# PEER expert dot products on the vector engine in two half-row passes, with renumbered progress counts

A Trainium2 kernel in raw Bass, reviewed for correctness before it was run.

## The reference

~~~python
import jax, jax.numpy as jnp
from jax import lax
import numpy as np
D_MODEL = 2048
BATCH = 1
SEQ = 256
DEPTH = 1
HEAD_DIM = 128
N_ATT_HEADS = 8
N_KV_GROUPS = 2
HEADS_PER_GROUP = N_ATT_HEADS // N_KV_GROUPS
ATT_WIDTH = N_ATT_HEADS * HEAD_DIM
KV_WIDTH = N_KV_GROUPS * HEAD_DIM
N_CONV_GROUPS = 8
CONV_WIDTH = N_CONV_GROUPS * HEAD_DIM
MIX_WIDTH = ATT_WIDTH + CONV_WIDTH
N_MIX_GROUPS = N_ATT_HEADS + N_CONV_GROUPS
N_BRANCH = 3
CMP_BLOCK = 32
CMP_STRIDE = 16
CMP_HIDDEN = 512
SLC_BLOCK = 64
N_SELECT = 16
WINDOW = 512
Q_BLOCK = 128
CONV_K = 3
PEER_HEADS = 8
N_KEYS = 128
N_EXPERTS = N_KEYS * N_KEYS
PEER_QDIM = 256
PEER_HALF = PEER_QDIM // 2
PEER_TOPK = 16
TOKEN_CHUNK = 128
ALPHA = (2.0 * DEPTH) ** 0.25
BETA = (8.0 * DEPTH) ** -0.25
LN_EPS = 1e-5
RMS_EPS = 1e-6
NEG_INF = -1e30
FORCE_BONUS = 1e4
SPLIT_SIZES = (ATT_WIDTH, KV_WIDTH, KV_WIDTH, KV_WIDTH, KV_WIDTH, KV_WIDTH, KV_WIDTH,
               N_ATT_HEADS * N_BRANCH, CONV_WIDTH, CONV_WIDTH, CONV_WIDTH)
IN_WIDTH = sum(SPLIT_SIZES)
kernel_name = 'hybrid_nsa_shortconv_peer_deepnorm'
def _layernorm(x, g, b):
    xf = x.astype(jnp.float32)
    mu = xf.mean(-1, keepdims=True)
    var = jnp.square(xf - mu).mean(-1, keepdims=True)
    return ((xf - mu) * lax.rsqrt(var + LN_EPS) * g + b).astype(x.dtype)
def _head_rmsnorm(y, g):
    B, S, _ = y.shape
    yf = y.astype(jnp.float32).reshape(B, S, N_MIX_GROUPS, HEAD_DIM)
    yf = yf * lax.rsqrt(jnp.mean(jnp.square(yf), -1, keepdims=True) + RMS_EPS)
    return (yf.reshape(B, S, MIX_WIDTH) * g).astype(y.dtype)
def _alibi_slopes():
    return 2.0 ** (-8.0 * jnp.arange(1, N_ATT_HEADS + 1, dtype=jnp.float32) / N_ATT_HEADS)
def _compress(kv, pos, w1, b1, w2):
    B, S, G, D = kv.shape
    n_cmp = (S - CMP_BLOCK) // CMP_STRIDE + 1
    idx = jnp.arange(n_cmp)[:, None] * CMP_STRIDE + jnp.arange(CMP_BLOCK)[None, :]
    blocks = kv[:, idx] + pos[None, None, :, None, :]
    blocks = blocks.transpose(0, 1, 3, 2, 4).reshape(B, n_cmp, G, CMP_BLOCK * D)
    return jax.nn.gelu(blocks @ w1 + b1) @ w2
def _nsa(q, k_cmp, v_cmp, k_slc, v_slc, k_win, v_win, gates):
    B, S = q.shape[:2]
    G, R, D = N_KV_GROUPS, HEADS_PER_GROUP, HEAD_DIM
    f32 = jnp.float32
    n_cmp = k_cmp.shape[1]
    n_slc = S // SLC_BLOCK
    n_sel = min(N_SELECT, n_slc)
    n_qb = S // Q_BLOCK
    scale = D ** -0.5
    slopes = _alibi_slopes().reshape(G, R)
    sl5 = slopes[None, :, :, None, None]
    sl6 = slopes[None, :, :, None, None, None]
    q = q.astype(f32)
    k_cmp, v_cmp = k_cmp.astype(f32), v_cmp.astype(f32)
    cmp_pos = jnp.arange(n_cmp, dtype=f32) * CMP_STRIDE + (CMP_BLOCK - 1) / 2.0
    cmp_end = jnp.arange(n_cmp) * CMP_STRIDE + CMP_BLOCK - 1
    ci = jnp.arange(n_cmp, dtype=f32)[:, None] * CMP_STRIDE
    sj = jnp.arange(n_slc, dtype=f32)[None, :] * SLC_BLOCK
    overlap = ((ci < sj + SLC_BLOCK) & (ci + CMP_BLOCK > sj)).astype(f32)
    k_blocks = k_slc.astype(f32).reshape(B, n_slc, SLC_BLOCK, G, D).transpose(0, 3, 1, 2, 4)
    v_blocks = v_slc.astype(f32).reshape(B, n_slc, SLC_BLOCK, G, D).transpose(0, 3, 1, 2, 4)
    k_wpad = jnp.pad(k_win.astype(f32), ((0, 0), (WINDOW, 0), (0, 0), (0, 0)))
    v_wpad = jnp.pad(v_win.astype(f32), ((0, 0), (WINDOW, 0), (0, 0), (0, 0)))
    b_ix = jnp.arange(B)[:, None, None, None]
    g_ix = jnp.arange(G)[None, :, None, None]
    jb = jnp.arange(n_slc)
    def block(nb):
        s0 = nb * Q_BLOCK
        t = s0 + jnp.arange(Q_BLOCK)
        tf = t.astype(f32)
        qb = lax.dynamic_slice_in_dim(q, s0, Q_BLOCK, axis=1).reshape(B, Q_BLOCK, G, R, D) * scale
        gb = lax.dynamic_slice_in_dim(gates, s0, Q_BLOCK, axis=1).reshape(B, Q_BLOCK, G, R, N_BRANCH)
        s = jnp.einsum('bqgrd,bngd->bgrqn', qb, k_cmp) - sl5 * (tf[:, None] - cmp_pos[None, :])
        valid = cmp_end[None, :] <= t[:, None]
        p_cmp = jax.nn.softmax(jnp.where(valid, s, NEG_INF), axis=-1) * valid
        o_cmp = jnp.einsum('bgrqn,bngd->bqgrd', p_cmp, v_cmp)
        imp = jnp.einsum('bgrqn,nj->bgqj', p_cmp, overlap)
        cur = t // SLC_BLOCK
        valid_s = jb[None, :] * SLC_BLOCK <= t[:, None]
        forced = (jb[None, :] == 0) | (jb[None, :] == cur[:, None]) | (jb[None, :] == cur[:, None] - 1)
        score = jnp.where(valid_s, imp + FORCE_BONUS * forced, -1.0)
        _, sel = lax.top_k(score, n_sel)
        kb = k_blocks[b_ix, g_ix, sel]
        vb = v_blocks[b_ix, g_ix, sel]
        pos = sel[..., None] * SLC_BLOCK + jnp.arange(SLC_BLOCK)
        dist = (t[:, None, None] - pos)[:, :, None]
        s = jnp.einsum('bqgrd,bgqkpd->bgrqkp', qb, kb) - sl6 * dist.astype(f32)
        s = jnp.where(dist >= 0, s, NEG_INF)
        p = jax.nn.softmax(s.reshape(B, G, R, Q_BLOCK, n_sel * SLC_BLOCK), axis=-1)
        p = p.reshape(B, G, R, Q_BLOCK, n_sel, SLC_BLOCK)
        o_slc = jnp.einsum('bgrqkp,bgqkpd->bqgrd', p, vb)
        kw = lax.dynamic_slice_in_dim(k_wpad, s0, WINDOW + Q_BLOCK, axis=1)
        vw = lax.dynamic_slice_in_dim(v_wpad, s0, WINDOW + Q_BLOCK, axis=1)
        posw = s0 - WINDOW + jnp.arange(WINDOW + Q_BLOCK)
        dw = t[:, None] - posw[None, :]
        mw = (dw >= 0) & (dw < WINDOW) & (posw[None, :] >= 0)
        s = jnp.einsum('bqgrd,bkgd->bgrqk', qb, kw) - sl5 * dw.astype(f32)
        p = jax.nn.softmax(jnp.where(mw, s, NEG_INF), axis=-1)
        o_win = jnp.einsum('bgrqk,bkgd->bqgrd', p, vw)
        o = gb[..., 0:1] * o_cmp + gb[..., 1:2] * o_slc + gb[..., 2:3] * o_win
        return o.reshape(B, Q_BLOCK, ATT_WIDTH)
    out = lax.map(block, jnp.arange(n_qb))
    return out.transpose(1, 0, 2, 3).reshape(B, S, ATT_WIDTH)
def _short_conv(u, gate_b, gate_c, conv_w):
    y = lax.conv_general_dilated(gate_c * u, conv_w[:, None, :].astype(u.dtype), window_strides=(1,),
                                 padding=[(CONV_K - 1, 0)], dimension_numbers=('NWC', 'WIO', 'NWC'),
                                 feature_group_count=CONV_WIDTH)
    return gate_b * y
def _peer(h, w_query, sub_keys, expert_u, expert_v):
    B, S, D = h.shape
    q = (h @ w_query).reshape(B, S, PEER_HEADS, 2, PEER_HALF).astype(jnp.float32)
    s = jnp.einsum('bshcd,hckd->bshck', q, sub_keys.astype(jnp.float32))
    top_s, top_i = lax.top_k(s, PEER_TOPK)
    cand = top_s[..., 0, :, None] + top_s[..., 1, None, :]
    cand = cand.reshape(B, S, PEER_HEADS, PEER_TOPK * PEER_TOPK)
    best_s, best_i = lax.top_k(cand, PEER_TOPK)
    i1 = jnp.take_along_axis(top_i[..., 0, :], best_i // PEER_TOPK, axis=-1)
    i2 = jnp.take_along_axis(top_i[..., 1, :], best_i % PEER_TOPK, axis=-1)
    eid = i1 * N_KEYS + i2
    g = jax.nn.softmax(best_s, axis=-1).astype(h.dtype)
    n_ch = (B * S) // TOKEN_CHUNK
    hc = h.reshape(n_ch, TOKEN_CHUNK, D)
    ec = eid.reshape(n_ch, TOKEN_CHUNK, PEER_HEADS, PEER_TOPK)
    gc = g.reshape(n_ch, TOKEN_CHUNK, PEER_HEADS, PEER_TOPK)
    def chunk(args):
        hx, e, gw = args
        a = jax.nn.gelu(jnp.einsum('td,thkd->thk', hx, expert_u[e]))
        return jnp.einsum('thk,thkd->td', gw * a, expert_v[e])
    return lax.map(chunk, (hc, ec, gc)).reshape(B, S, D)
def setup_inputs(seed: int = 0) -> dict:
    key = jax.random.key(seed)
    ks = jax.random.split(key, 24)
    L, D = DEPTH, D_MODEL
    nrm = lambda k, shape, sc: jax.random.normal(k, shape, jnp.float32) * sc
    col_scale = np.concatenate([
        np.ones(ATT_WIDTH), np.ones(KV_WIDTH), np.full(KV_WIDTH, BETA), np.ones(KV_WIDTH),
        np.full(KV_WIDTH, BETA), np.ones(KV_WIDTH), np.full(KV_WIDTH, BETA),
        np.ones(N_ATT_HEADS * N_BRANCH), np.full(CONV_WIDTH, BETA), np.ones(CONV_WIDTH),
        np.ones(CONV_WIDTH)]).astype(np.float32)
    return {
        'x': nrm(ks[0], (BATCH, SEQ, D), 1.0),
        'w_in': nrm(ks[1], (L, D, IN_WIDTH), D ** -0.5) * jnp.asarray(col_scale),
        'cmp_k_pos': nrm(ks[2], (L, CMP_BLOCK, HEAD_DIM), 0.1),
        'cmp_k_w1': nrm(ks[3], (L, CMP_BLOCK * HEAD_DIM, CMP_HIDDEN), (CMP_BLOCK * HEAD_DIM) ** -0.5),
        'cmp_k_b1': nrm(ks[4], (L, CMP_HIDDEN), 0.01),
        'cmp_k_w2': nrm(ks[5], (L, CMP_HIDDEN, HEAD_DIM), CMP_HIDDEN ** -0.5),
        'cmp_v_pos': nrm(ks[6], (L, CMP_BLOCK, HEAD_DIM), 0.1),
        'cmp_v_w1': nrm(ks[7], (L, CMP_BLOCK * HEAD_DIM, CMP_HIDDEN), (CMP_BLOCK * HEAD_DIM) ** -0.5),
        'cmp_v_b1': nrm(ks[8], (L, CMP_HIDDEN), 0.01),
        'cmp_v_w2': nrm(ks[9], (L, CMP_HIDDEN, HEAD_DIM), CMP_HIDDEN ** -0.5),
        'conv_w': nrm(ks[10], (L, CONV_K, CONV_WIDTH), 0.5),
        'head_norm_g': 1.0 + nrm(ks[11], (L, MIX_WIDTH), 0.02),
        'w_out': nrm(ks[12], (L, MIX_WIDTH, D), BETA * MIX_WIDTH ** -0.5),
        'ln1_g': 1.0 + nrm(ks[13], (L, D), 0.02),
        'ln1_b': nrm(ks[14], (L, D), 0.01),
        'w_query': nrm(ks[15], (L, D, PEER_HEADS * PEER_QDIM), D ** -0.5),
        'sub_keys': nrm(ks[16], (L, PEER_HEADS, 2, N_KEYS, PEER_HALF), PEER_HALF ** -0.5),
        'expert_u': nrm(ks[17], (L, N_EXPERTS, D), D ** -0.5),
        'expert_v': nrm(ks[18], (L, N_EXPERTS, D), BETA),
        'ln2_g': 1.0 + nrm(ks[19], (L, D), 0.02),
        'ln2_b': nrm(ks[20], (L, D), 0.01),
    }
def reference(x, w_in, cmp_k_pos, cmp_k_w1, cmp_k_b1, cmp_k_w2, cmp_v_pos, cmp_v_w1, cmp_v_b1,
              cmp_v_w2, conv_w, head_norm_g, w_out, ln1_g, ln1_b, w_query, sub_keys, expert_u,
              expert_v, ln2_g, ln2_b):
    B, S, _ = x.shape
    offs = np.cumsum(SPLIT_SIZES)[:-1].tolist()
    for l in range(DEPTH):
        proj = x @ w_in[l]
        q, k_c, v_c, k_s, v_s, k_w, v_w, gate_logits, u, gate_b, gate_c = jnp.split(proj, offs, axis=-1)
        grp = lambda t: t.reshape(B, S, N_KV_GROUPS, HEAD_DIM)
        kc = _compress(grp(k_c), cmp_k_pos[l], cmp_k_w1[l], cmp_k_b1[l], cmp_k_w2[l])
        vc = _compress(grp(v_c), cmp_v_pos[l], cmp_v_w1[l], cmp_v_b1[l], cmp_v_w2[l])
        gates = jax.nn.sigmoid(gate_logits).reshape(B, S, N_ATT_HEADS, N_BRANCH)
        o_att = _nsa(q.reshape(B, S, N_ATT_HEADS, HEAD_DIM), kc, vc, grp(k_s), grp(v_s),
                     grp(k_w), grp(v_w), gates).astype(x.dtype)
        o_conv = _short_conv(u, gate_b, gate_c, conv_w[l])
        mix = _head_rmsnorm(jnp.concatenate([o_att, o_conv], axis=-1), head_norm_g[l])
        h = _layernorm(ALPHA * x + mix @ w_out[l], ln1_g[l], ln1_b[l])
        x = _layernorm(ALPHA * h + _peer(h, w_query[l], sub_keys[l], expert_u[l], expert_v[l]),
                       ln2_g[l], ln2_b[l])
    return x
_drawn_inputs = setup_inputs
def setup_inputs(seed=0):
    import zlib
    import numpy as np
    out = dict(_drawn_inputs(seed))
    spreads = {}
    factors = {'cmp_k_pos': 3.051, 'cmp_k_b1': 31.207, 'cmp_v_b1': 2.96, 'ln2_g': 8.508, 'ln2_b': 16.746}
    for name, (base, spread) in spreads.items():
        noise = np.random.default_rng([zlib.crc32(name.encode()), seed]).standard_normal(out[name].shape)
        drawn = base * np.exp(spread * noise) if base else spread * noise
        out[name] = __import__('jax').numpy.asarray(drawn.astype(out[name].dtype))
    for name, factor in factors.items():
        out[name] = (out[name] * factor).astype(out[name].dtype)
    return out
~~~

## The kernel before

This version passed the check below.

Parts that the change does not touch are left out, as marked.

~~~python
import concourse.bass as bass
from concourse import mybir
F32 = mybir.dt.float32
F32R = mybir.dt.float32r
BF16 = mybir.dt.bfloat16
U32 = mybir.dt.uint32
I32 = mybir.dt.int32
ALU = mybir.AluOpType
ACT = mybir.ActivationFunctionType
AX = mybir.AxisListType
P = 128
D = 2048
SEQ = 256
KC = D // P
HD = 128
NH, NG = 8, 2
R = NH // NG
ATT_W = NH * HD
CONV_W = 1024
KV0 = ATT_W
GATE0 = KV0 + 6 * 256
U0 = GATE0 + 3 * NH
B0 = U0 + CONV_W
C0 = B0 + CONV_W
NCMP = (SEQ - 32) // 16 + 1
CHID = 512
NKEY = 128
TOPK = 16
NU = 16
RU = 8
RU_X = 6
U_WIDE = 126
RV = 7
RV_X = 6
V_WIDE = 90
RX = 2
AHEAD = 4
EARLY_V = 4
PH = 8
V0_PICKS = TOPK * PH
PE_PICKS = V0_PICKS + TOPK
RD = 8
SPLIT = TOPK * NU - 12
HALF = D // 2
FD = 40
FX = 16
FG = FD - FX
ROWS = (NKEY - FD) * NKEY
ROWS_X = (NKEY - FX) * NKEY
X_FIRST = 24
LATE_AT = 112
SUM0_AT = 8
G_TOK = 8
NG_T = P // G_TOK
IDS_AT = {(0, 4): 1, (8, 9): 10, (9, 1): 11, (9, 9): 12, (10, 1): 13, (10, 9): 14, (11, 1): 15}
IDS_AT.update({(n, 1): n + 1 for n in range(1, 9)})
UNIT_AT = {(64 * (n - 3) + 4) // 5 + 4: n for n in range(4, 13)}
# ... lines 58 to 60 left out
HTW = SEQ + 2
TCOL = (slice(0, P), slice(P + 2, SEQ + 2))
JOBS = [(0, (0,)), (1, (0,)), (0, (1,)), (1, (1,))] + [(h, (0, 1)) for h in range(2, PH)]
QBANK = (4, 2)
SBANK = (7, 6)
ALPHA = 2.0 ** 0.25
SCALE = HD ** -0.5
LN_EPS = 1e-5
RMS_EPS = 1e-6
MASKED = 1e30
SLOPES = [2.0 ** (-8.0 * (h + 1) / NH) for h in range(NH)]
RING = 6
TILES = 22
KORD = [[0, 1, 2, 3, 8, 9, 10, 11, 4, 5, 6, 7, 12, 13, 14, 15]] + [list(range(KC))] * 3
def item_table():
# ... lines 76 to 80 left out
    order += [("O", j, i) for j in range(4) for i in range(KC)]
    return order
ORDER = item_table()
ITEM = {key: n for n, key in enumerate(ORDER)}
N_ITEMS = len(ORDER)
def T(t, c):
    return ITEM["T", t, c]
def C(q):
    return ITEM["C", q]
def O(j, i):
    return ITEM["O", j, i]
def done(t):
    return T(t, 7) + 1
def chunk_end(n):
    return T(n // 2, 4 * (n % 2) + 3) + 1 if n < 2 * TILES else O((n - 2 * TILES) // 4, 4 * (n % 4) + 3) + 1
def chunk_loads(n):
    return n // 4 + (n % 4 >= 2)
def key_of(f):
    return NKEY - FX + f if f < FX else NKEY - FD + f - FX
def ring(m, first, wide, at):
    if m < at:
        return m % first, m // first + 1
    slot = m % wide
    return slot, (m - at) // wide + 1 + (at // first if slot < first else 0)
def u_ring(m):
    return ring(m, RU_X, RU, U_WIDE)
def v_ring(m):
    return ring(m, RV_X, RV, V_WIDE)
def kind_of(t):
    return ("c", "c", "K", "V", "Q", "Q", "C", "U", "B", "C", "U", "B", "K", "V", "Q", "Q", "C", "U", "B", "C", "U", "B")[t]
def evicted(t):
    act_tiles = [i for i in range(TILES) if kind_of(i) in "KVQC"]
    dve_tiles = [i for i in range(TILES) if kind_of(i) in "cUB"]
    return ("acc_act", act_tiles.index(t) + 1) if t in act_tiles else ("acc_dve", dve_tiles.index(t) + 1)
TAP_AT = {7: ((8, 2), (8, 3), (8, 4)), 10: ((12, 0), (12, 2), (12, 3)), 17: ((19, 0), (19, 2), (19, 3)),
          20: ((21, 5), (21, 6), (21, 7))}
def build(nc, x, w_in, cmp_k_pos, cmp_k_w1, cmp_k_b1, cmp_k_w2, cmp_v_pos, cmp_v_w1, cmp_v_b1, cmp_v_w2,
          conv_w, head_norm_g, w_out, ln1_g, ln1_b, w_query, sub_keys, expert_u, expert_v, ln2_g, ln2_b, out):
    x_v = x[0].rearrange("(t p) d -> p t d", p=P)
    out_v = out[0].rearrange("(t p) d -> p t d", p=P)
    win_v = w_in[0].rearrange("(k p) c -> p k c", p=P)
    kv_v = w_in[0][:, KV0 + 512:GATE0].rearrange("(k p) (b v g c) -> v g b p k c", p=P, b=2, v=2, g=NG)
    wout_v = w_out[0].rearrange("(k p) c -> p k c", p=P)
    wq_v = w_query[0].rearrange("(k p) c -> p k c", p=P)
    w1_v = [w[0].rearrange("(j p) c -> p j c", p=P) for w in (cmp_k_w1, cmp_v_w1)]
    base = (nc.sbuf_base + 511) // 512 * 512
    top = [base]
    def at(name, shape, dt, offset=None):
        n = 2 if dt is BF16 else 4
        for s in shape[1:]:
# ... lines 131 to 133 left out
        assert offset + n <= nc.sbuf_usable_end, name
        return nc.alloc_sbuf_tensor_at(name, shape, dt, offset=offset)
    K = 1024
    o_act = top[0]
    act_hi = at("act_hi", [P, KC, SEQ], F32R)
    act_lo = at("act_lo", [P, KC, SEQ], F32R)
# ... lines 140 to 146 left out
    top[0] = oc + 128 * K
    xh = at("xh", [P, 2, D], F32, oc + 16 * K)
    mix_hi = at("mix_hi", [P, KC, SEQ], F32R, oc + 32 * K)
    mix_lo = at("mix_lo", [P, KC, SEQ], F32R, oc + 48 * K)
    pos = [oc + 64 * K]
    def tmp(name, shape, dt=F32):
# ... lines 153 to 157 left out
        assert pos[0] <= oc + 112 * K, name
        return t
    kT = [tmp("kT0", [P, 2, SEQ]), kT1]
    v_sb = [tmp("v_sb0", [P, 2, 2, HD]), v_sb1]
# ... lines 162 to 193 left out
    sq = at("sq", [P, 8, SEQ], F32, oc + 108 * K)
    w1_ring = at("w1_ring", [P, 5, 2, CHID], F32, oc + 108 * K)
    blk = at("blk", [P, 32, 30], F32, o_qT)
    blk_hl = at("blk_hl", [P, 2, 32, 64], F32R, oc + 32 * K)
    hraw = at("hraw", [62, 2, CHID], F32, oc + 48 * K)
    hid = at("hid", [32, 2, CHID], F32, oc + 52 * K)
    hidT = at("hidT", [P, 2, 4, 32], F32, oc + 56 * K)
    w2 = at("w2", [P, 2, 4, HD], F32, oc + 58 * K)
    gw_hl = at("gw_hl", [P, KC, 64], F32R, oc + 48 * K)
    gw = at("gw", [P, KC, 24], F32, oc + 52 * K)
    g_raw = at("g_raw", [56, SEQ], F32, oc + 54 * K)
    hT = at("hT", [P, KC, HTW], F32, o_act)
    mixr = at("mixr", [P, KC, P], F32, o_act + 16 * K + 512)
    skeys = at("skeys", [P, 16, P], F32, oc + 64 * K)
    ln_g = at("ln_g", [P, D], F32, oc + 118 * K)
    ln_b = at("ln_b", [P, D], F32, oc + 56 * K)
    hT2 = at("hT2", [P, KC, SEQ], F32, o_act)
    kept = at("kept", [P, TOPK], I32, o_act + 16 * K + 128)
    wide = at("wide", [P, TOPK], F32, o_act + 16 * K + 192)
    w_late = at("w_late", [P, 2, TOPK], F32, o_act + 16 * K + 256)
    uT = at("uT", [P, 2, 4, P], F32, oc + 48 * K)
    wo_ring = at("wo_ring", [P, 4, 4, 512], F32, o_ring)
    wq_ring = [at(f"wq_ring{i}", [P, 4, 4, 512], F32, (oc + 64 * K, oc + 32 * K)[i]) for i in range(2)]
    scores = at("scores", [P, 16, 2, NKEY], F32, oc + 112 * K)
    rpos = [oc + 104 * K]
    def rtmp(name, shape, dt=F32):
        n = 4
        for s in shape[1:]:
            n *= s
        t = at(name, shape, dt, rpos[0])
        rpos[0] += (n + 31) // 32 * 32
        assert rpos[0] <= oc + 112 * K, name
        return t
    rs2 = rtmp("rs2", [P, 2, NKEY])
    t_val = rtmp("t_val", [P, 2, TOPK])
    t_idx = rtmp("t_idx", [P, 2, TOPK], U32)
    t_idf = rtmp("t_idf", [P, 2, TOPK])
    cand = rtmp("cand", [P, 16, 16])
    cand2 = rtmp("cand2", [P, 16, 16])
    b_idx = rtmp("b_idx", [P, TOPK], U32)
    b_ij = rtmp("b_ij", [P, 2, TOPK], U32)
    b_ijf = rtmp("b_ijf", [P, 2, TOPK])
    eq = rtmp("eq", [P, 2, TOPK, 16])
# ... lines 237 to 241 left out
    b_id = at("b_id", [P, 2, NU, TOPK], F32, o_lo + 2 * K)
    u_dot = at("u_dot", [P, NU, TOPK], F32, o_lo + 4 * K)
    gate = at("gate", [P, NU, TOPK], F32, o_lo + 5 * K)
    n_max = at("n_max", [P, NU], F32, o_lo + 6 * K)
# ... lines 246 to 255 left out
    hot1 = at("hot1", [P, 2, G_TOK, FD], F32, o_lo + 9 * K + 512)
    hot2 = at("hot2", [P, 2, G_TOK, NKEY], F32, o_act + 8 * K)
    dense0 = at("dense0", [P, FD, P], F32, oc + 96 * K)
    dense1x = at("dense1x", [P, FX, P], F32, oc + 56 * K)
    dense1g = at("dense1g", [P, FG, P], F32, oc + 116 * K)
    y0 = at("y0", [P, D], F32, oc + 96 * K)
    skT = at("skT", [P, 16, P], F32, oc + 96 * K)
    o_u = o_act + 16 * K + 512
    u_home = [o_u + 16 * K, o_u + 24 * K] + [o_ring + 8 * K * i for i in range(4)] + [o_u, o_u + 8 * K]
    v_home = [oc + 64 * K + 8 * K * i for i in range(4)] + [oc + 32 * K, oc + 40 * K, o_act]
    u_slot = [at(f"u_slot{i}", [P, D], F32, u_home[i]) for i in range(RU)]
    x_slot = [at(f"x_slot{i}", [P, D], F32, o_u + 8 * K * i) for i in range(RX)]
    v_slot = [at(f"v_slot{i}", [P, D], F32, v_home[i]) for i in range(RV)]
# ... lines 269 to 271 left out
    ln2g_sb = at("ln2g_sb", [P, D], F32, oc + 48 * K)
    ln2b_sb = at("ln2b_sb", [P, D], F32, o_act + 8 * K)
    ident = at("ident", [P, P], F32)
    ident_a = at("ident_a", [P, P], F32)
# ... lines 276 to 286 left out
    psum_all = nc.alloc_psum_tensor("psum_all", [P, 8, 512], F32)
    bank = [psum_all[:, i, :] for i in range(8)]
    names = """s_ident s_const s_small s_cw2 s_skeys s_lnrow s_ln2row s_out
# ... lines 290 to 295 left out
        sk_mm sk_ok wq_used q_mm qp_ok gb_mm gb_ok score_mm score_ok
        ids_ok exp_ok dots_done gelu_ok coef_ok diag_ok v_used v_dve eps2_ok var2_ok std2_ok
        ut_mm ut_ok xs_mm xa_ok weigh_ok t0_part part_ok v_scaled v_left pick_mm pick_ok hot_ok key_ok dense_mm dense_ok dense_used t0_sum t1_sum t1_left final_ok""".split()
    S = {n: nc.alloc_semaphore(n) for n in names}
    s_w = [nc.alloc_semaphore(f"s_w{i}") for i in range(4)]
    s_x = [nc.alloc_semaphore(f"s_x{i}") for i in range(4)]
    s_wh = [nc.alloc_semaphore(f"s_wh{i}") for i in range(4)]
    s_w1 = [nc.alloc_semaphore(f"s_w1_{i}") for i in range(5)]
    s_wa = [nc.alloc_semaphore(f"s_wa{i}") for i in range(4)]
    s_wb = [nc.alloc_semaphore(f"s_wb{i}") for i in range(4)]
    s_u = [nc.alloc_semaphore(f"s_u{i}") for i in range(RU)]
    s_xu = [nc.alloc_semaphore(f"s_xu{i}") for i in range(RX)]
    s_v = [nc.alloc_semaphore(f"s_v{i}") for i in range(RV)]
    s_d = [nc.alloc_semaphore(f"s_d{i}") for i in range(RD)]
    def bview(i, *shape):
# ... lines 311 to 314 left out
        if len(shape) == 1:
            return bank[i][:, 0:n]
        return bank[i][:, 0:n].rearrange("p (%s) -> p %s" % (" ".join(names_), " ".join(names_)),
                                         **dict(zip(names_, shape)))
    def raw_item(n):
        key = ORDER[n]
        if key[0] == "C":
            return w1_ring[:, key[1] // 2 % 5, key[1] % 2, :]
        if key[0] == "O":
            return wo_ring[:, key[2] // 4, key[2] % 4, :]
        t, c = key[1:]
        return w_ring[:, (2 * t + c // 4) % 4, 2 * (c % 4):2 * (c % 4) + 2, :].rearrange("p k c -> p (k c)")
    def same_bank_before(n):
        before = [m for m in range(n) if JOBS[m][0] % 2 == JOBS[n][0] % 2]
        return before[-1] + 1 if before else 0
    def gb_count(n):
        return sum(1 for h, ts in JOBS[:n + 1] if 0 in ts)
    def query_done(n):
        h, ts = JOBS[n]
        if h % 2 and 1 in ts:
            return "wq_used", 2 * h + 2
        return "q_mm", sum(1 for g, us in JOBS[:n + 1] if not (g % 2 and 1 in us))
    block_cm = nc.Block()
    block = block_cm.__enter__()
    @block.sync
    def _(sp):
        def load_x(q):
            sp.dma_start(xh[:, :, 512 * q:512 * q + 512], x_v[:, :, 512 * q:512 * q + 512]).then_inc(s_x[q], 16)
        def load_tile(n):
            t, hh = divmod(n, 2)
# ... lines 345 to 348 left out
            if kind in "KV":
                for b in range(2):
                    sp.dma_start(w_ring[:, n % 4, :, 128 * b:128 * b + 128], kv_v["KV".index(kind), g, b][:, rows, :]
                                 ).then_inc(s_w[n % 4], 16)
                return
            col = KV0 + 256 * t if t < 2 else (0, 0, 0, 256, C0, U0, B0, C0 + 256, U0 + 256, B0 + 256)[(t - 2) % 10] + 512 * g
            for m in range(2):
# ... lines 356 to 383 left out
            sp.dma_start(x_slot[i % RX][:, :], expert_u[0][first:first + NKEY, :]).then_inc(s_xu[i % RX], 16)
        sp.wait_ge(S["slot_used"], O(3, 7) + 1)
        load_wq(1, 0)
        load_wq(1, 2)
        sp.wait_ge(S["slot_used"], N_ITEMS)
        sp.dma_start(ln_b[:, :], ln1_b.partition_broadcast(P).rearrange("p a d -> p (a d)")).then_inc(S["s_lnb"], 16)
        load_wq(1, 1)
        sp.wait_ge(S["t1_mm"], 4)
        for i in range(RX):
            load_x_block(i)
        sp.wait_ge(S["h1_ok"], 1)
        load_wq(1, 3)
        for j in range(2, 4):
            for q in range(4):
                sp.wait_ge(S["wq_used"], 4 * (j - 2) + q + 1)
                load_wq(j, q)
        for i in range(RX, FX):
            sp.wait_ge(S["ut_mm"], 4 * (i - RX + 1))
            load_x_block(i)
        for f in range(FD):
            if f < RD:
                sp.wait_ge(S["dots_done"], TOPK * NU - RU + f + 1)
            else:
                sp.wait_ge(S["dense_used"], f - RD + 1)
            first = NKEY * key_of(f)
            sp.dma_start(u_slot[f % RD][:, :], expert_v[0][first:first + NKEY, :]).then_inc(s_d[f % RD], 16)
        sp.wait_ge(S["dots_done"], TOPK * NU)
        for row, src in ((ln2g_sb, ln2_g), (ln2b_sb, ln2_b)):
            sp.dma_start(row[:, :], src.partition_broadcast(P).rearrange("p a d -> p (a d)")
                         ).then_inc(S["s_ln2row"], 16)
        sp.wait_ge(S["final_ok"], 1)
        last = TOPK * NU - 1
        sp.wait_ge(s_v[v_ring(last)[0]], 16 * v_ring(last)[1])
        sp.dma_start(out_v[:, 0, :], y0[:, :]).then_inc(S["s_out"], 16)
        for q in range(4):
            sp.wait_ge(S["final_ok"], q + 2)
            sp.dma_start(out_v[:, 1, 512 * q:512 * q + 512], xh[:, 1, 512 * q:512 * q + 512]).then_inc(S["s_out"], 16)
        sp.wait_ge(S["s_out"], 16 * 5)
    @block.gpsimd
    def _(pool):
        nc.gpsimd.memset(ident[:, :], 0.0)
        pool.drain()
        nc.gpsimd.affine_select(out=ident[:, :], in_=ident[:, :], compare_op=ALU.not_equal, fill=1.0,
                                base=0, pattern=[[-1, P]], channel_multiplier=1).then_inc(S["s_ident"], 1)
        small = [
            (prow[40:72, :], cmp_k_pos[0]),
            (prow[72:104, :], cmp_v_pos[0]),
            (prow[0:24, :], conv_w[0].rearrange("j (b c) -> (j b) c", c=P)),
# ... lines 432 to 437 left out
        for dst, src in small:
            pool.dma_start(dst, src).then_inc(S["s_small"], 16)
        nc.gpsimd.memset(blk_hl[:, :, :, 30:32].bitcast(F32), 0.0)
        nc.gpsimd.memset(gw_hl[:, :, 24:32].bitcast(F32), 0.0)
# ... lines 442 to 457 left out
        nc.gpsimd.iota(distc[:, :, :], [[128, 2], [-16, 16]], base=0, channel_multiplier=1, **kw)
        pool.drain()
        nc.gpsimd.tensor_scalar(distc[:, :, :], distc[:, :, :], -15.5, None, ALU.add)
        nc.gpsimd.affine_select(out=dist1[:, :], in_=dist1[:, :], compare_op=ALU.is_ge, fill=MASKED,
                                base=128, pattern=[[-1, 256]], channel_multiplier=1)
        nc.gpsimd.affine_select(out=dist0[:, :], in_=dist0[:, :], compare_op=ALU.is_ge, fill=MASKED,
                                base=0, pattern=[[-1, 128]], channel_multiplier=1)
        pool.drain()
        nc.gpsimd.affine_select(out=distc[:, :, :], in_=distc[:, :, :], compare_op=ALU.is_ge, fill=MASKED,
                                base=-31, pattern=[[128, 2], [-16, 16]], channel_multiplier=1)
        nc.gpsimd.affine_select(out=validc[:, :, :], in_=validc[:, :, :], compare_op=ALU.is_ge, fill=0.0,
                                base=-31, pattern=[[128, 2], [-16, 16]], channel_multiplier=1)
        pool.drain()
        pool.nop().then_inc(S["s_const"], 1)
        def load_w1(i):
            if i >= 5:
                pool.wait_ge(S["lo_done"], C(2 * (i - 5) + 1) + 1)
            pool.dma_start(w1_ring[:, i % 5, :, :], w1_v[i // 16][:, 2 * (i % 16):2 * (i % 16) + 2, :]
                           ).then_inc(s_w1[i % 5], 16)
        pool.wait_ge(s_w[2], 32)
        for i in range(3):
            load_w1(i)
        pool.dma_start(gw[:, :, :], win_v[:, :, GATE0:GATE0 + 24]).then_inc(S["s_gw"], 16)
        for i in range(3, 8):
            load_w1(i)
        for kv in range(2):
            pool.dma_start(w2[:, kv, :, :], (cmp_k_w2, cmp_v_w2)[kv][0].rearrange("(m p) d -> p m d", p=P)
                           ).then_inc(S["s_cw2"], 16)
        for i in range(8, 32):
            load_w1(i)
        pool.wait_ge(S["lo_done"], C(63) + 1)
        pool.dma_start(ln_g[:, :], ln1_g.partition_broadcast(P).rearrange("p a d -> p (a d)")).then_inc(S["s_lnrow"], 16)
        pool.wait_ge(S["slot_used"], done(21))
        pool.dma_start(skeys[:, :, :], sub_keys[0].rearrange("h c n d -> n (h c) d")).then_inc(S["s_skeys"], 16)
        def gather_u(n, k):
            m = TOPK * n + k
            if k == 0:
                pool.wait_ge(S["ids_ok"], n + 2 if n else 1)
            if m == 8:
                pool.wait_ge(S["ids_ok"], 2)
            if 2 <= m <= 5:
                pool.wait_ge(S["t1_mm"], m - 1)
            if m == U_WIDE:
                pool.wait_ge(S["ut_mm"], 4 * FX)
            if RU_X <= m < U_WIDE:
                pool.wait_ge(S["dots_done"], m - RU_X + 1)
            elif m >= U_WIDE + RU - RU_X:
                pool.wait_ge(S["dots_done"], m - RU + 1)
            slot = u_ring(m)[0]
            nc.gpsimd.indirect_dma_start(out=u_slot[slot][:, :], out_offset=None, in_=expert_u[0],
                                         in_offset=bass.IndirectOffsetOnAxis(ap=eid[:, n, k:k + 1], axis=0),
                                         bounds_check=ROWS_X - 1, oob_is_err=False).then_inc(s_u[slot], 16)
        def gather_v(n, k):
            m = TOPK * n + k
            if m == 0:
                pool.wait_ge(S["wq_used"], 12)
            if m == EARLY_V:
                pool.wait_ge(S["wq_used"], 16)
            if m == V_WIDE:
                pool.wait_ge(S["xs_mm"], FX)
            if RV_X <= m < V_WIDE:
                pool.wait_ge(S["v_used"], m - RV_X + 1)
            elif V_WIDE + RV - RV_X <= m < PE_PICKS + RV:
                pool.wait_ge(S["v_used"], m - RV + 1)
            if m >= PE_PICKS + RV:
                pool.wait_ge(S["v_dve"], m - RV - PE_PICKS + 1)
                if m - RV >= SPLIT:
                    pool.wait_ge(S["v_left"], m - RV - SPLIT + 1)
            src = bass.IndirectOffsetOnAxis(ap=eid[:, n, k:k + 1], axis=0)
            slot, bound = v_ring(m)[0], ROWS if n < NU - 2 else ROWS_X
            nc.gpsimd.indirect_dma_start(out=v_slot[slot][:, :], out_offset=None, in_=expert_v[0], in_offset=src,
                                         bounds_check=bound - 1, oob_is_err=False).then_inc(s_v[slot], 16)
        for m in range(TOPK * AHEAD):
            gather_u(m // TOPK, m % TOPK)
# ... lines 532 to 545 left out
    def _(pe):
# ... lines 547 to 567 left out
        def transpose_unit(u):
# ... lines 569 to 572 left out
            for kk in range(2):
                for t in range(2):
                    col = 128 * (2 * u + kk)
                    ins = nc.tensor.transpose(bank[4 + u % 4][:, 256 * kk + 128 * t:256 * kk + 128 * t + 128],
                                              xh[:, t, col:col + 128], ident[:, :])
            ins.then_inc(S["tr_done"], 1)
        def c_slot(q):
# ... lines 580 to 708 left out
        def scores_of(n):
# ... lines 710 to 729 left out
            ins.then_inc(S["score_mm"], 1)
        def spin(count):
            for _ in range(count):
                nc.tensor.matmul(bank[3][:, 0:P], ident[:, :], ident[:, :], start=True, stop=True)
# ... lines 734 to 749 left out
        for t in range(2, TILES):
            sem, count = evicted(t - 2)
            pe.wait_ge(S[sem], count)
            for c in range(8):
                if t < 10:
# ... lines 755 to 868 left out
        def pick_transposes(t):
            pe.wait_ge(S["coef_ok"], (PH, NU - 2)[t])
            units = slice(PH * t, PH * t + PH)
            for i, src in enumerate((b_id[:, 0, units, :], b_id[:, 1, units, :], b_val[:, units, :])):
# ... lines 873 to 978 left out
        for m in range(SPLIT, TOPK * NU):
# ... lines 980 to 983 left out
            slot, uses = v_ring(m)
            pe.wait_ge(s_v[slot], 16 * uses)
            for q in range(2):
                ins = nc.tensor.matmul(bank[q][:, :], diag[:, m % TOPK, :], v_slot[slot][:, 512 * q:512 * q + 512],
# ... lines 988 to 993 left out
    def _(act):
# ... lines 995 to 1066 left out
        def square(n, convs):
# ... lines 1068 to 1071 left out
            nc.scalar.activation(sq[:, 2 * n:2 * n + 2, :], y_sb[:, 2 * n:2 * n + 2, :], ACT.Square
                                 ).then_inc(S["squared"], 1)
        def log_rms(n, count):
            act.wait_ge(S["norm_mm"], count)
            nc.scalar.activation(sq[:, 2 * n:2 * n + 2, :], bview(2 + n, 2, SEQ), ACT.Ln, bias=eps[:, 0:1])
        def inverse_rms(n):
# ... lines 1078 to 1082 left out
        def mix_att(g):
            act.wait_ge(S["mixf_ready"], (1, 2)[g])
            nc.scalar.activation(mix_hi[:, R * g:R * g + R, :], y_sb[:, 0:4, :], ACT.Copy).then_inc(S["mix_hi_ok"], 1)
        def mix_conv(g, b0, b1, count):
            act.wait_ge(S["mixf_ready"], count)
            nc.scalar.activation(mix_hi[:, NH + R * g + b0:NH + R * g + b1, :], y_sb[:, 4 + b0:4 + b1, :], ACT.Copy
                                 ).then_inc(S["mix_hi_ok"], 1)
# ... lines 1090 to 1206 left out
        def query_out(n):
            h, ts = JOBS[n]
            b = h % 2
            cols = slice(0 if 0 in ts else P + 2, SEQ + 2 if 1 in ts else P + 2)
            sem, count = query_done(n)
            act.wait_ge(S[sem], count)
            nc.scalar.activation(qp[:, b, :, cols], psum_all[:, QBANK[b]:QBANK[b] + 2, cols], ACT.Copy
                                 ).then_inc(S["qp_ok"], 1)
# ... lines 1215 to 1217 left out
            nc.scalar.activation(gb[0:2, b, :].rearrange("p (c n) -> p c n", c=2),
                                 psum_all[0:2, QBANK[b]:QBANK[b] + 2, 384:512], ACT.Copy).then_inc(S["gb_ok"], 1)
        def score_out(n):
            h, ts = JOBS[n]
            act.wait_ge(S["score_mm"], n + 1)
            if h == 3:
                act.wait_ge(S["h1_ok"], 1)
            nc.scalar.activation(scores[:, 2 * h + ts[0]:2 * h + ts[-1] + 1, :, :],
                                 bview(SBANK[h % 2], 2, 2, NKEY)[:, ts[0]:ts[-1] + 1, :, :], ACT.Copy
                                 ).then_inc(S["score_ok"], 1)
        row_out(0, 12, 14, 3, 4)
        root_of(0)
        query_out(0)
        stats_out(0, 6)
        gb_out(0)
        score_out(0)
        def expo_gate(n):
            act.wait_ge(S["ids_ok"], n + 2)
            nc.scalar.activation(b_val[:, n, :], b_val[:, n, :], ACT.Exp, bias=n_max[:, n:n + 1],
                                 scale=lnrs[:, n // PH:n // PH + 1], accum_out=g_sum[:, n:n + 1]).then_inc(S["exp_ok"], 1)
        def gelu_unit(n):
            act.wait_ge(S["dots_done"], TOPK * (n + 1))
            nc.scalar.activation(u_dot[:, n, :], u_dot[:, n, :], ACT.Gelu_apprx_tanh).then_inc(S["gelu_ok"], 1)
        def scaled(m):
            n, k = divmod(m, TOPK)
            if k == 0:
                act.wait_ge(S["coef_ok"], n + 1)
            slot, uses = v_ring(m)
            act.wait_ge(s_v[slot], 16 * uses)
            nc.scalar.activation(v_slot[slot][:, :], v_slot[slot][:, :], ACT.Copy, scale=gate[:, n, k:k + 1]
                                 ).then_inc(S["v_scaled"], 1)
        def sums_out(t):
            act.wait_ge(*((S["t0_part"], 1), (S["v_used"], PE_PICKS))[t])
            for q in range(4):
                ins = nc.scalar.activation((sum0, sum1)[t][:, 4 * q:4 * q + 4, :].rearrange("p c t -> p (c t)"),
                                           bank[(4, 0)[t] + q][:, :], ACT.Copy)
            ins.then_inc(S["part_ok"], 1)
        def root(t):
            act.wait_ge(S["var2_ok"], t + 1)
            nc.scalar.activation(l2rs[:, t:t + 1], l2mv[:, t, 1:2], ACT.Sqrt, bias=eps2[:, 0:1]
                                 ).then_inc(S["std2_ok"], 1)
        query_out(1)
        gb_out(1)
# ... lines 1261 to 1364 left out
    def _(dve):
        V = nc.vector
# ... lines 1367 to 1440 left out
        def conv_out(t):
# ... lines 1442 to 1445 left out
            dve.drain().then_inc(S["y_conv"], 1)
        def normed(g, n, count):
            dve.wait_ge(S["rms_ok"], count)
            for b in range(2 * n, 2 * n + 2):
                col = 24 + NH * (b // 4) + R * g + b % 4
                V.scalar_tensor_tensor(y_sb[:, b, :], y_sb[:, b, :], params[:, col:col + 1], sq[:, b, :],
                                       ALU.mult, ALU.mult)
        def lo_att(g, count):
            dve.wait_ge(S["mix_hi_ok"], count)
            V.tensor_tensor(mix_lo[:, R * g:R * g + R, :], y_sb[:, 0:4, :], mix_hi[:, R * g:R * g + R, :].bitcast(F32),
                            ALU.subtract)
        def lo_conv(g, b0, b1, count):
            dve.wait_ge(S["mix_hi_ok"], count)
            c = NH + R * g
            V.tensor_tensor(mix_lo[:, c + b0:c + b1, :], y_sb[:, 4 + b0:4 + b1, :], mix_hi[:, c + b0:c + b1, :].bitcast(F32),
# ... lines 1461 to 1592 left out
        def last_row(t):
            cols = xh[:, t, 1536:2048]
            V.scalar_tensor_tensor(cols, cols, ALPHA, bank[t][:, :], ALU.mult, ALU.add).then_inc(S["row3_ok"], 1)
            dve.drain()
            V.bn_stats(lnst[:, t, 3, :], cols)
# ... lines 1598 to 1606 left out
        def token_major(t, half):
            if half == 0:
                V.scalar_tensor_tensor(xh[:, t, :], xh[:, t, :], lnmv[:, t, 0:1], ln_g[:, :], ALU.subtract, ALU.mult)
            else:
                V.scalar_tensor_tensor(xh[:, t, :], xh[:, t, :], lnrs[:, t:t + 1], ln_b[:, :], ALU.mult, ALU.add)
            dve.drain()
        dve.wait_ge(S["slot_used"], N_ITEMS)
# ... lines 1614 to 1621 left out
        def first_ids():
# ... lines 1623 to 1629 left out
            V.tensor_tensor(cand2[:, 0:4, :].rearrange("p a (h b) -> p (a h) b", h=2),
                            t_val[:, 0, 0:8].unsqueeze(2).to_broadcast([P, 8, 8]),
                            t_val[:, 1, 0:8].unsqueeze(1).to_broadcast([P, 8, 8]), ALU.add)
            dve.drain()
            V.tensor_copy(t_idf[:, :, 0:8], t_idx[:, :, 0:8])
# ... lines 1635 to 1653 left out
            for a in range(2):
                V.tensor_reduce(b_id[:, a, 0, 0:8], eq[:, a, 0:8, 0:8], AX.X, ALU.add)
            dve.drain()
            V.scalar_tensor_tensor(eid[:, 0, 0:8], b_id[:, 0, 0, 0:8], float(NKEY), b_id[:, 1, 0, 0:8], ALU.mult, ALU.add
                                   ).then_inc(S["ids_ok"], 1)
        def ids(n):
            t, h = divmod(n, PH)
            if 1 <= n < PH:
                dve.wait_ge(S["score_ok"], h + 1 if h < 2 else h + 3)
            src = scores[:, 2 * h + t, :, :]
# ... lines 1664 to 1675 left out
            V.tensor_tensor(cand[:, :, :], t_val[:, 0, :].unsqueeze(2).to_broadcast([P, 16, 16]),
                            t_val[:, 1, :].unsqueeze(1).to_broadcast([P, 16, 16]), ALU.add)
            dve.drain()
            V.tensor_copy(t_idf[:, :, :], t_idx[:, :, :])
# ... lines 1680 to 1692 left out
            V.tensor_single_scalar(b_ij[:, 1, :], b_idx[:, :], 15, ALU.bitwise_and)
            dve.drain()
            V.tensor_copy(b_ijf[:, :, :], b_ij[:, :, :])
            dve.drain()
            V.tensor_tensor(eq[:, :, :, :].rearrange("p a k s -> p (a k) s"),
                            b_ijf[:, :, :].rearrange("p a k -> p (a k)").unsqueeze(2).to_broadcast([P, 2 * TOPK, 16]),
                            iota16[:, :].unsqueeze(1).to_broadcast([P, 2 * TOPK, 16]), ALU.is_equal)
            dve.drain()
            for a in range(2):
                V.tensor_tensor(eq[:, a, :, :], eq[:, a, :, :],
                                t_idf[:, a, :].unsqueeze(1).to_broadcast([P, TOPK, 16]), ALU.mult)
            dve.drain()
            V.tensor_reduce(b_id[:, :, n, :], eq[:, :, :, :], AX.X, ALU.add)
            dve.drain()
            new = slice(0 if n else 8, TOPK)
            V.scalar_tensor_tensor(eid[:, n, new], b_id[:, 0, n, new], float(NKEY), b_id[:, 1, n, new], ALU.mult, ALU.add
                                   ).then_inc(S["ids_ok"], 1)
        def dot(n, k):
            m = TOPK * n + k
            slot, uses = u_ring(m)
            dve.wait_ge(s_u[slot], 16 * uses)
            V.scalar_tensor_tensor(u_slot[slot][:, :], u_slot[slot][:, :], 1.0, xh[:, n // PH, :], ALU.mult, ALU.mult,
                                   accum_out=u_dot[:, n, k:k + 1]).then_inc(S["dots_done"], 1)
        def late_weights():
            for n in range(NU - 2, NU):
                i = n - NU + 2
                dve.wait_ge(S["exp_ok"], n + 1)
                V.reciprocal(g_inv[:, n:n + 1], g_sum[:, n:n + 1])
                dve.drain()
                V.tensor_scalar(w_late[:, i, :], b_val[:, n, :], g_inv[:, n:n + 1], None, ALU.mult)
                dve.drain()
                V.scalar_tensor_tensor(b_val[:, n, :], b_id[:, 0, n, :], float(NKEY - FX), w_late[:, i, :], ALU.is_ge, ALU.mult)
            dve.drain()
        def gates_of(n):
            if n < NU - 2:
                dve.wait_ge(S["exp_ok"], n + 1)
                V.reciprocal(g_inv[:, n:n + 1], g_sum[:, n:n + 1])
            V.tensor_scalar(kept[:, :], b_id[:, 0, n, :], float(NKEY - FX), -1.0, ALU.is_lt, ALU.mult)
            dve.wait_ge(S["gelu_ok"], n + 1)
            dve.drain()
            if n < NU - 2:
                V.tensor_scalar(b_val[:, n, :], b_val[:, n, :], g_inv[:, n:n + 1], None, ALU.mult)
                dve.drain()
                V.tensor_tensor(gate[:, n, :], u_dot[:, n, :], b_val[:, n, :], ALU.mult)
                V.scalar_tensor_tensor(wide[:, :], b_id[:, 0, n, :], float(NKEY - FX), b_val[:, n, :], ALU.is_ge, ALU.mult)
                dve.drain()
                V.tensor_tensor(gate[:, n, :].bitcast(I32), gate[:, n, :].bitcast(I32), kept[:, :], ALU.bitwise_and)
                dve.drain()
                V.tensor_tensor(b_val[:, n, :], gate[:, n, :], wide[:, :], ALU.add)
                dve.drain()
                V.scalar_tensor_tensor(gate[:, n, :], b_id[:, 0, n, :], float(NKEY - FD), gate[:, n, :], ALU.is_lt, ALU.mult)
            else:
                V.tensor_tensor(gate[:, n, :], u_dot[:, n, :], w_late[:, n - NU + 2, :], ALU.mult)
                dve.drain()
                V.tensor_tensor(gate[:, n, :].bitcast(I32), gate[:, n, :].bitcast(I32), kept[:, :], ALU.bitwise_and)
# ... lines 1748 to 1774 left out
        def add_row(m):
            n, k = divmod(m, TOPK)
            slot, uses = v_ring(m)
            dve.wait_ge(s_v[slot], 16 * uses)
            V.scalar_tensor_tensor(xh[:, 1, :], v_slot[slot][:, :], gate[:, n, k:k + 1], xh[:, 1, :], ALU.mult, ALU.add)
            dve.drain().then_inc(S["v_dve"], 1)
        def add_right(m):
            n, k = divmod(m, TOPK)
            slot, uses = v_ring(m)
            dve.wait_ge(s_v[slot], 16 * uses)
            V.scalar_tensor_tensor(xh[:, 1, HALF:D], v_slot[slot][:, HALF:D], gate[:, n, k:k + 1], xh[:, 1, HALF:D],
                                   ALU.mult, ALU.add)
            dve.drain().then_inc(S["v_dve"], 1)
        def stats_of(t):
# ... lines 1789 to 1830 left out
        for b in (NG_T - 2, NG_T - 1):
            weigh(1, b)
        V.tensor_scalar(xh[:, 1, :], xh[:, 1, :], ALPHA, None, ALU.mult)
        dve.drain()
        for m in range(PE_PICKS, TOPK * NU):
# ... lines 1836 to 1842 left out
            if m == TOPK * NU - 8:
# ... lines 1844 to 1847 left out
                dve.drain()
                V.scalar_tensor_tensor(y0[:, :], y0[:, :], l2rs[:, 0:1], ln2b_sb[:, :], ALU.mult, ALU.add
                                       ).then_inc(S["final_ok"], 1)
            if m == TOPK * NU - 3:
# ... lines 1852 to 1872 left out
_INS = ['x', 'w_in', 'cmp_k_pos', 'cmp_k_w1', 'cmp_k_b1', 'cmp_k_w2', 'cmp_v_pos', 'cmp_v_w1', 'cmp_v_b1',
        'cmp_v_w2', 'conv_w', 'head_norm_g', 'w_out', 'ln1_g', 'ln1_b', 'w_query', 'sub_keys', 'expert_u',
        'expert_v', 'ln2_g', 'ln2_b']
def kernel(**inputs):
# ... lines 1877 to 1882 left out
    for name in _INS:
        a = _np.ascontiguousarray(inputs[name])
        arrays[f"in_{name}_dram"] = a
        args.append(nc.dram_tensor(f"in_{name}_dram", a.shape, _mybir.dt.from_np(a.dtype), kind="ExternalInput").ap())
    out = nc.dram_tensor("out_0_dram", (1, SEQ, D), _mybir.dt.float32, kind="ExternalOutput").ap()
# ... lines 1888 to 1891 left out
~~~

## The change

Each gathered expert row is now multiplied with the token in two 1024-column passes instead of one 2048-column pass. The left partial sum goes to `u_dot` and the right one to a small two-deep buffer, `u_right`. After the sixteenth pick of a unit the vector engine drains and adds the two partial sums for the whole unit in one instruction. That add raises `dots_done` once more per unit, so every wait on the semaphore is renumbered through `dots_value`, and the Gelu waits for the add.

~~~diff
--- before.py
+++ after.py
@@ -105,8 +105,10 @@
 def u_ring(m):
     return ring(m, RU_X, RU, U_WIDE)
 def v_ring(m):
     return ring(m, RV_X, RV, V_WIDE)
+def dots_value(count):
+    return count + (count - 1) // TOPK
 def kind_of(t):
     return ("c", "c", "K", "V", "Q", "Q", "C", "U", "B", "C", "U", "B", "K", "V", "Q", "Q", "C", "U", "B", "C", "U", "B")[t]
 def evicted(t):
     act_tiles = [i for i in range(TILES) if kind_of(i) in "KVQC"]
@@ -211,8 +213,9 @@
     kept = at("kept", [P, TOPK], I32, o_act + 16 * K + 128)
     wide = at("wide", [P, TOPK], F32, o_act + 16 * K + 192)
     w_late = at("w_late", [P, 2, TOPK], F32, o_act + 16 * K + 256)
     uT = at("uT", [P, 2, 4, P], F32, oc + 48 * K)
+    u_right = at("u_right", [P, 2, TOPK], F32, o_act + 16 * K + 384)
     wo_ring = at("wo_ring", [P, 4, 4, 512], F32, o_ring)
     wq_ring = [at(f"wq_ring{i}", [P, 4, 4, 512], F32, (oc + 64 * K, oc + 32 * K)[i]) for i in range(2)]
     scores = at("scores", [P, 16, 2, NKEY], F32, oc + 112 * K)
     rpos = [oc + 104 * K]
@@ -401,14 +404,14 @@
             sp.wait_ge(S["ut_mm"], 4 * (i - RX + 1))
             load_x_block(i)
         for f in range(FD):
             if f < RD:
-                sp.wait_ge(S["dots_done"], TOPK * NU - RU + f + 1)
+                sp.wait_ge(S["dots_done"], dots_value(TOPK * NU - RU + f + 1))
             else:
                 sp.wait_ge(S["dense_used"], f - RD + 1)
             first = NKEY * key_of(f)
             sp.dma_start(u_slot[f % RD][:, :], expert_v[0][first:first + NKEY, :]).then_inc(s_d[f % RD], 16)
-        sp.wait_ge(S["dots_done"], TOPK * NU)
+        sp.wait_ge(S["dots_done"], dots_value(TOPK * NU))
         for row, src in ((ln2g_sb, ln2_g), (ln2b_sb, ln2_b)):
             sp.dma_start(row[:, :], src.partition_broadcast(P).rearrange("p a d -> p (a d)")
                          ).then_inc(S["s_ln2row"], 16)
         sp.wait_ge(S["final_ok"], 1)
@@ -499,11 +502,11 @@
                 pool.wait_ge(S["t1_mm"], m - 1)
             if m == U_WIDE:
                 pool.wait_ge(S["ut_mm"], 4 * FX)
             if RU_X <= m < U_WIDE:
-                pool.wait_ge(S["dots_done"], m - RU_X + 1)
+                pool.wait_ge(S["dots_done"], dots_value(m - RU_X + 1))
             elif m >= U_WIDE + RU - RU_X:
-                pool.wait_ge(S["dots_done"], m - RU + 1)
+                pool.wait_ge(S["dots_done"], dots_value(m - RU + 1))
             slot = u_ring(m)[0]
             nc.gpsimd.indirect_dma_start(out=u_slot[slot][:, :], out_offset=None, in_=expert_u[0],
                                          in_offset=bass.IndirectOffsetOnAxis(ap=eid[:, n, k:k + 1], axis=0),
                                          bounds_check=ROWS_X - 1, oob_is_err=False).then_inc(s_u[slot], 16)
@@ -1235,9 +1238,9 @@
             act.wait_ge(S["ids_ok"], n + 2)
             nc.scalar.activation(b_val[:, n, :], b_val[:, n, :], ACT.Exp, bias=n_max[:, n:n + 1],
                                  scale=lnrs[:, n // PH:n // PH + 1], accum_out=g_sum[:, n:n + 1]).then_inc(S["exp_ok"], 1)
         def gelu_unit(n):
-            act.wait_ge(S["dots_done"], TOPK * (n + 1))
+            act.wait_ge(S["dots_done"], (TOPK + 1) * (n + 1))
             nc.scalar.activation(u_dot[:, n, :], u_dot[:, n, :], ACT.Gelu_apprx_tanh).then_inc(S["gelu_ok"], 1)
         def scaled(m):
             n, k = divmod(m, TOPK)
             if k == 0:
@@ -1710,10 +1713,15 @@
         def dot(n, k):
             m = TOPK * n + k
             slot, uses = u_ring(m)
             dve.wait_ge(s_u[slot], 16 * uses)
-            V.scalar_tensor_tensor(u_slot[slot][:, :], u_slot[slot][:, :], 1.0, xh[:, n // PH, :], ALU.mult, ALU.mult,
-                                   accum_out=u_dot[:, n, k:k + 1]).then_inc(S["dots_done"], 1)
+            V.scalar_tensor_tensor(u_slot[slot][:, 0:HALF], u_slot[slot][:, 0:HALF], 1.0, xh[:, n // PH, 0:HALF], ALU.mult,
+                                   ALU.mult, accum_out=u_dot[:, n, k:k + 1])
+            V.scalar_tensor_tensor(u_slot[slot][:, HALF:D], u_slot[slot][:, HALF:D], 1.0, xh[:, n // PH, HALF:D], ALU.mult,
+                                   ALU.mult, accum_out=u_right[:, n % 2, k:k + 1]).then_inc(S["dots_done"], 1)
+            if k == TOPK - 1:
+                dve.drain()
+                V.tensor_tensor(u_dot[:, n, :], u_dot[:, n, :], u_right[:, n % 2, :], ALU.add).then_inc(S["dots_done"], 1)
         def late_weights():
             for n in range(NU - 2, NU):
                 i = n - NU + 2
                 dve.wait_ge(S["exp_ok"], n + 1)
~~~

## The check

The check is the build for the chip, then a run in the instruction-level simulator with its race detector on. The run must end, and the outputs must be finite and agree with the reference within bounds. The ways it can end:

A. it passes
B. a data race: two accesses to the same memory (SBUF, PSUM or DRAM) that nothing orders, a PSUM bank conflict among them
C. a semaphore race: a wait that different increments can meet, or an increment or clear that is not ordered with a wait and can change what the wait sees
D. deadlock or hang: instructions wait on each other for ever, whether the build finds the cycle, the simulator stops, or the run times out
E. NaN or inf turns up in an output or on the way
F. wrong values: finite, but they differ from the reference by more than the check allows
G. a read of memory that was never written or still holds another tile's data, or an access out of bounds
H. the build refuses the kernel: no space, an operand or instruction that the hardware rules do not allow, or a check of the builder such as low-precision accumulation
I. the chip stops the program with an error

## The review, before the run

**Counts on `dots_done`.** The vector engine is the only writer. Each dot gives one increment, on its right-half instruction, and each unit gives one more on its add. After dot m = count-1 the value is count plus the adds of earlier units, (count-1)//16, which is what `dots_value` returns.
- Count 16 gives 16 (the add is 17). Count 17 gives 18, which is dot (1,0).
- Count 249 gives 264 and count 256 gives 271. The final total is 272, so every wait is reachable.
- `slot_used` already counts to N_ITEMS, 22·8 + 64 + 64 = 304, so 272 is no new range.
- `gather_u` never passes a count below 1: m = 6 gives `m - RU_X + 1` = 1, and m = 128 gives 121.

**Gelu.** `act.wait_ge(S["dots_done"], (TOPK + 1) * (n + 1))` is met only by unit n's add, because all increments come from one in-order engine. ACT therefore reads finished sums. `gates_of(n)` still waits for `gelu_ok`. The add follows dot (n,15) directly and waits on nothing external, so no new cycle arises.

**Slot reuse.** The left-half instruction carries no increment. A gather or a dense load into the slot relies on the right-half increment implying that the earlier left-half instruction is complete. VectorE is a strict FIFO. The kernel already uses this on another strict FIFO engine: `sums_out` issues four ACT instructions and increments only on the last. Many of the drains elsewhere address a different hazard, a later instruction reading before an earlier write has landed. This is safe if the detector treats DVE as it treats ACT.

**`u_dot` and `u_right` on the vector engine.** The add reads both after `dve.drain()`, so all 32 accumulator outputs have landed. `u_right[:, n % 2]` is written again in unit n+2, after unit n+1's drain, so the add's read is over. The next dots write another unit's row of `u_dot`. The accumulator output overwrites, as it did before, so `u_right` needs no zeroing, and all sixteen columns are written before the add.

**Placement.** `u_right` takes 2·16·4 = 128 bytes at `o_act + 16K + 384`, bytes 384 to 512.
- `hT` ends at 16·258·4 = 16K + 128. `kept` covers 128–192, `wide` 192–256 and `w_late` 256–384.
- `mixr` and the slots at `o_u` start at 512. `hot2`, `ln2b_sb` and the v slot at `o_act` end by 16K.
- The early occupant is `act_lo`. Its PE reads precede the output projection, and the vector engine passes `dve.wait_ge(S["slot_used"], N_ITEMS)` before token-major work and the dots.
- A small buffer in the omitted lines could sit there, but the visible layout leaves exactly this gap.

**Dense and final loads.** The first eight SP dense loads wait for 264 to 271, one per last use of slots 0 to 7. The layer-norm rows wait for 271. Only the last add is outstanding then, and it touches neither the slots nor those rows.

**Shapes and hardware rules.** Both passes are [128, 1024] fp32 with matching operands. All operands start at partition 0, so the rule about inputs in different quadrants does not apply. Offset 384 is aligned for fp32.

**Numerics.** Only the order of an fp32 sum changes, and expert selection does not depend on it. Picks whose gather is skipped by the bounds check still give a throwaway value, which the `kept` bit mask clears. The in-place products are elementwise the same as before.

**Least trust.** The unmarked left-half instruction under the race detector comes first. After it comes any wait on `dots_done` in the omitted code that kept the old numbering. All the visible waits, on SP, Pool and ACT, are converted.

Chances: A 0.86, B 0.06, C 0.01, D 0.01, E 0.01, F 0.02, G 0.01, H 0.01, I 0.01.

Forecast: A.

## The result

The version passed the check. It also gave the right result on a Trainium2 chip.

## Which parts matter

Each of these was run through the same check:

- the change without its part at lines 405 to 405 (from `sp.wait_ge(S["dots_done"], TOPK * NU - RU + f + 1)`) of the kernel before: failed with a data race ("RaceCondition: Single-core race (core 0) / WRITE(u_slot0_150) without proper synchronization with prior op WRITE(u_slot0_150) that updates s_u0 to 576, but this WRITE only waited on s_u0 >= 560. Both are SDMA packets (numbered per (queue, engine) ring, over the whole run, in the order their producers registered them): prior is packets on SWDGE queue 0 (qPoolDynamic) engines 0,1,2,3,4,5,6,7,8,9,10,11,12,13,14,15 (#426 on engine 0); current is packets on HWDGE queue of SP (qSPDynamicHW) engines 0,1,2,3,4,5,6,7,8,9,10,11,12,13,14,15 (#173 on engine 0): diff")
- the change without its part at lines 503 to 505 (from `pool.wait_ge(S["dots_done"], m - RU_X + 1)`) of the kernel before: failed with a data race ("RaceCondition: Single-core race (core 0) / WRITE(u_slot4_154) without proper synchronization with prior op WRITE(u_slot4_154) that updates s_u4 to 48, but this WRITE only waited on s_u4 >= 32. Both are SDMA packets (numbered per (queue, engine) ring, over the whole run, in the order their producers registered them): prior is packets on SWDGE queue 0 (qPoolDynamic) engines 0,1,2,3,4,5,6,7,8,9,10,11,12,13,14,15 (#61 on engine 0); current is packets on SWDGE queue 0 (qPoolDynamic) engines 0,1,2,3,4,5,6,7,8,9,10,11,12,13,14,15 (#67 on engine 0): same ring (e")
- the change without its part at lines 1239 to 1715 (from `act.wait_ge(S["dots_done"], TOPK * (n + 1))`) of the kernel before: deadlocked ("DeadlockException: Deadlock detected! / simulate(): machine quiescent with 49 timeline(s) still parked — deadlock: /   core 0 I-11813: parked on SemWait { wait: SyncWait { sync_type: semaphore, id: 242, ant_name: Some("s_v1"), wait_mode: sem_ge_imm, wait_value: Some(96), wait_reg: None }, receive_overhead_ns: 8 }")

## Why

The version holds because every visible wait on `dots_done` was moved to the new numbering together with the producer, and the new buffer is ordered on the one engine that uses it.

**Slot reuse by the gathers.** Pool may refill a row slot only after that slot's previous dot. `dots_value(count)` returns `count + (count - 1) // TOPK`, which is the semaphore value when dot `count - 1` finishes.
- The old and new numbers agree up to count 16, so gathers 6 to 21 wait for the same values either way.
- Gather 22 goes to slot 4 and must follow dot 16. Dot 16 now gives 18, while the old wait was 17.
- The value 17 is unit 0's add, when the newest finished dot on slot 4 is dot 10, which had waited for `s_u4` 32. Gather 16 raises `s_u4` to 48.
- The run with the Pool waits left at the old form reports exactly this: prior op to 48, "only waited on s_u4 >= 32".

**The first eight dense loads on SP.** Slot 0 is last used by dot 248, whose value is 249 + 15 = 264.
- The old wait of 249 is met by dot 234 (235 + 14).
- By then slot 0's newest finished dot is 232, which had waited for 35 · 16 = 560, while gather 240 raises `s_u0` to 576.
- The run with line 405 left alone names 576 against 560.

**Producer and waits must change together.** One run put back the single-pass dot and the old Gelu count but kept the renumbered SP and Pool waits.
- `dots_done` then rises once per dot. On Pool, `gather_u` for pick 102 comes after the gather of pick 101 and waits for `dots_value(97)` = 103.
- On the vector engine, dot 102 comes after dot 101 and is the 103rd increment. It waits for `s_u[0]` ≥ 288, which only gather 102 supplies. Pool and the vector engine therefore wait on each other by pick 102 at the latest.
- The printed waiter, `s_v1` ≥ 96, corresponds to value pick 31, which Pool also issues. That fits a stopped Pool. The interleaving of `gather_u` and `gather_v` is in omitted lines, so which wait parked first is not settled.

**The add and the Gelu.** `dve.drain()` stands between the accumulator writes and the add, so the add reads landed sums. The add's increment brings the count to 17 · (n + 1), which `act.wait_ge(S["dots_done"], (TOPK + 1) * (n + 1))` names, so ACT cannot read or rewrite the row before the add. Leaving out the drain, or the Gelu count alone, was not run. With the old Gelu count, unit 0 would be released at 16, by the last dot before its add.

**The unmarked left half.** Of the two passes, only the right-half instruction increments. The refill of a slot's left 1024 columns is ordered by the vector engine finishing its instructions in order. The detector accepted this in the passing run.

**`u_right`.** Bytes 384 to 512 past `o_act + 16 * K` lie after `w_late` and before the buffers at 512. The index `n % 2` keeps unit n + 1's writes off the row being added. Whether a one-deep buffer would also pass was not run.

The final SP wait, `dots_value(TOPK * NU)`, was not tested alone. It follows waits on `dense_used` in the same queue, so whether its renumbering is needed is not shown.

## On a chip

This version also gave the right result on a Trainium2 chip, so the pass is confirmed for that one reported result. One point to check for a chip is whether a vector instruction's results have landed when the next one reads them: the Trainium skill's page on VectorE reports stale same-engine reads measured on trn2, and the code answers with `dve.drain()` before the add. Nothing shown tells how much time the split costs or saves there.

## The review in hindsight

The review was right, with letter A. The deciding step was to compute the semaphore value after each dot, "Count 16 gives 16 (the add is 17). Count 17 gives 18", and to hold each visible wait on SP, Pool and ACT against it. Two of the runs with parts left out confirm those numbers: they fail at the first places where the old and new counts part in Pool's gathers and SP's dense loads.

It gave the least trust to the left-half instruction without an increment and left that safe "if the detector treats DVE as it treats ACT". There were grounds to lean that way: the engine's queue is in order, and `sums_out` marks only the last of four ACT instructions. The pass closed the condition. Its second worry, an unconverted wait in omitted code, was fair to state, and no failure came of it. No real flaw shows in the review.

## What to carry to other kernels

When an instruction is split and a progress semaphore gains extra increments, write the value after each step as a formula and check every wait on every engine against it, starting at the first step where the old and new counts differ. A wait left at the old number can be met too early, which showed here as a data race on a reused slot; waits raised without the extra increments can deadlock, as they did here. Partial sums that the same vector engine then reads need a drain or a wait between the writes and the read, and a consumer on another engine must wait for the combining instruction.
